# A change to a kernel

A Trainium2 kernel in Tile for eight cores. Each change is traced through the code before it is run; then its result is given, and at the end why.

## The inputs

From the reference program:

~~~python
D_MODEL = 1024
BATCH = 1
SEQ = 512
DEPTH = 2
CHUNK = 64
MIX_WIDTH = D_MODEL
SSM_WIDTH = MIX_WIDTH // 2
SSM_GROUP_CH = 16
SSM_GROUPS = SSM_WIDTH // SSM_GROUP_CH
SSM_STATE = 64
DT_MIN = 1e-3
DT_MAX = 1e-1
ATTN_WIDTH = MIX_WIDTH - SSM_WIDTH
HEAD_DIM = 64
N_HEADS = ATTN_WIDTH // HEAD_DIM
Q_BLOCK = 128
IN_WIDTH = SSM_WIDTH + 3 * ATTN_WIDTH + N_HEADS
PEER_HEADS = 8
PEER_N_KEYS = 128
PEER_EXPERTS = PEER_N_KEYS * PEER_N_KEYS
PEER_TOPK = 16
PEER_QUERY_DIM = 128
PEER_HALF = PEER_QUERY_DIM // 2
PEER_BLOCK = 128
RMS_EPS = 1e-6
kernel_name = "hybrid_s5_fox_peer_trunk"
~~~

The reference program's inputs, by name, type and shape, before any split over the cores:

~~~text
x: bfloat16 [1, 512, 1024]
norm1_g: bfloat16 [2, 1024]
w_in: bfloat16 [2, 1024, 2056]
ssm_lambda_re: bfloat16 [2, 32, 64]
ssm_lambda_im: bfloat16 [2, 32, 64]
ssm_log_dt: bfloat16 [2, 32]
ssm_b_re: bfloat16 [2, 32, 64, 16]
ssm_b_im: bfloat16 [2, 32, 64, 16]
ssm_c_re: bfloat16 [2, 32, 16, 64]
ssm_c_im: bfloat16 [2, 32, 16, 64]
ssm_d: bfloat16 [2, 32, 16]
ssm_w_glu: bfloat16 [2, 512, 512]
ssm_b_glu: bfloat16 [2, 512]
fox_b_f: bfloat16 [2, 8]
g_ssm_out: bfloat16 [2, 512]
g_attn_out: bfloat16 [2, 512]
w_o: bfloat16 [2, 1024, 1024]
norm2_g: bfloat16 [2, 1024]
peer_w_q: bfloat16 [2, 1024, 1024]
peer_keys: bfloat16 [2, 8, 2, 128, 64]
peer_u: bfloat16 [2, 16384, 1024]
peer_v: bfloat16 [2, 16384, 1024]
norm_f: bfloat16 [1024]
~~~

## The kernel

This version passes the check below. Parts that the changes do not touch are left out, as marked.

~~~python
import math
import concourse.bass as bass
from concourse import mybir
F32 = mybir.dt.float32
BF = mybir.dt.bfloat16
U32 = mybir.dt.uint32
ALU = mybir.AluOpType
ACTF = mybir.ActivationFunctionType
AX = mybir.AxisListType
RG = [list(range(8))]
EPS = 1e-6
NEG = -1e30
MAGIC = 12582912.0
TWO_PI_LO = 6.2831850
def input_shard_spec():
    m = ("core_a", "core_b", "hbm")
    return {
        "ssm_lambda_re": (None, m, None),
        "ssm_lambda_im": (None, m, None),
        "ssm_log_dt": (None, m),
        "ssm_b_re": (None, m, None, None),
        "ssm_b_im": (None, m, None, None),
# ... lines 23 to 29 left out
def kernel(tc, ins, outs):
# ... lines 31 to 34 left out
    W, R, EV = {}, {}, {}
    table = [None]
    TAB = {"Exp": "e", "Ln": "e", "Gelu_apprx_tanh": "g", "Tanh": "g", "Sin": "s"}
    def isap(x):
        return hasattr(x, "tensor") and hasattr(x, "partition_size")
    def nm(x):
        return x.tensor.name if isap(x) else x[:].tensor.name
    def free(ap):
        n = 1
        for d in ap.shape[1:]:
            n *= d
        return n
    TICK, T0 = 8192 / 2400.0, 8.8
    cols = {}
    def pe_time(t, c, rows):
        k = int((t + T0) / TICK)
        if cols.get(k - 1, 0.0) < 3060:
            c = c * 1.6
        cols[k] = cols.get(k, 0.0) + c0_(c, k) * rows / 128.0
        return c
    def c0_(c, k):
        return c * (1200.0 if cols.get(k - 1, 0.0) < 3060 else 1950.0)
# ... lines 57 to 96 left out
        def __init__(self, e, name):
            self.e, self.n = e, name
# ... lines 99 to 132 left out
    V, S, G, T = Eng(nc.vector, "DVE"), Eng(nc.scalar, "ACT"), Eng(nc.gpsimd, "POOL"), Eng(nc.tensor, "PE")
    def dma(out_, in_, q="SP"):
        n = free(out_) * out_.shape[0] * 2
        t = clk[q] = clk[q] + 0.5
        for v in (W.get(nm(out_)), R.get(nm(out_))):
            if v and v[1] != "DMA":
                t = max(t, v[0])
        if q == "SP":
            clk[q] = t
        c = n / 340e3 * (2.4 if out_.shape[-1] * 2 < 512 else 1.0)
        clk["DMA"] = max(clk["DMA"], t) + max(0.05, c)
        W[nm(out_)] = (clk["DMA"] + 1.6, "DMA")
        {"SP": nc.sync, "ACT": nc.scalar, "POOL": nc.gpsimd}[q].dma_start(out=out_, in_=in_)
    class Slots:
        def __init__(self, pool, bufs):
            self.p, self.b, self.h = pool, bufs, {}
        def tile(self, shape, dtype, **k):
            t = self.p.tile(shape, dtype, **k)
            h = self.h.setdefault(k.get("tag", k.get("name")), [])
            b = k.get("bufs", self.b)
            h.append(nm(t))
            if len(h) > b:
                o = h[-b - 1]
                u = max(W.get(o, (0.0,))[0], R.get(o, (0.0,))[0])
                R[nm(t)] = (u, "slot")
            return t
    now = [0.0]
    def sig(name, *deps):
        EV[name] = max([now[0]] + [W[nm(x)][0] for x in deps])
    def ready(need):
        t = 0.0
        for x in need or ():
            if isinstance(x, float):
                t -= x
            elif isinstance(x, str):
                if x not in EV:
                    return None
                t = max(t, EV[x])
            else:
                t = max(t, W.get(nm(x), (0.0,))[0])
        return t
# ... lines 174 to 189 left out
    with ExitStack() as es:
        const = es.enter_context(tc.sbuf_pool(name="const", bufs=1))
        wts = Slots(es.enter_context(tc.sbuf_pool(name="wts", bufs=1, reuse_waits="tile")), 1)
        ssm = es.enter_context(tc.sbuf_pool(name="ssm", bufs=1))
        big = Slots(es.enter_context(tc.sbuf_pool(name="big", bufs=1, reuse_waits="tile")), 1)
        work = Slots(es.enter_context(tc.sbuf_pool(name="work", bufs=1, reuse_waits="tile")), 1)
# ... lines 196 to 200 left out
        def mm_t(name="mm"):
            return pmm.tile([128, 512], F32, tag="mm", name=name)
        def mmb_t(name="mmb"):
            return pmm.tile([128, 1024], BF, tag="mm", name=name)
        def po_t(name="po"):
            return ppo.tile([128, 512], F32, tag="po", name=name)
        def tr_t(dtype, name="tr"):
            return ptr.tile([128, 512 if dtype == F32 else 1024], dtype, tag="tr", name=name)
        def ut_t():
            return ptr.tile([128, 1024], BF, tag="utr", name="utr")
        def warm_up(n):
            po = po_t("pwarm")
            for _ in range(n):
                nc.tensor.matmul(po[:], lhsT=identb[:], rhs=identb[:].unsqueeze(1).to_broadcast([128, 4, 128]), start=True, stop=True)
# ... lines 215 to 231 left out
        xs = big.tile([128, 8192], BF, tag="wq", name="xs")
        xnat = xs[:, 0:4096].rearrange("p (t d) -> p t d", t=4)
        RB = work.tile([128, 512], F32, tag="mixed", name="RB")
        preS = ExitStack()
        pre = preS.enter_context(tc.sbuf_pool(name="pre", bufs=1, reuse_waits="tile"))
        grow = const.tile([16, 128], BF, name="grow")
        dma(grow[0:16, :], ins["norm1_g"].rearrange("l (k p) -> (l k) p", p=128), "ACT")
        lam = pre.tile([8, 2, 128], BF, name="lam")
        for c_, nm_ in enumerate(("ssm_lambda_re", "ssm_lambda_im")):
            dma(lam[:, c_, 0:64], ins[nm_].rearrange("l g p -> (l g) p"), "ACT")
        ldt = pre.tile([128, 8], BF, name="ldt")
        dma(ldt[:], ins["ssm_log_dt"][:].rearrange("l g -> (l g)").unsqueeze(0).to_broadcast([128, 8]), "ACT")
        dd = pre.tile([8, 16], BF, name="dd")
# ... lines 245 to 247 left out
        CN = pre.tile([64, 2, 2, 2, 64], BF, name="CN")
        for o_, nm_ in enumerate(("ssm_c_re", "ssm_c_im")):
            dma(CN[:, :, 0, o_, :], ins[nm_].rearrange("l g h p -> (g h) l p"), "POOL")
        X1b = pre.tile([128, 8, 16], BF, name="X1b")
        X2b = pre.tile([128, 8, 16], BF, name="X2b")
# ... lines 253 to 255 left out
        def load_wi(l, dst):
            for c0, off, n, m in ((0, 1024, 64, 64), (64, 2048, 1, 1), (66, 512, 64, 64), (130, 0, 64, 64), (194, 1536, 64, 64)):
                dma(dst[:, :, c0 : c0 + n], ins["w_in"][l, :, bass.ds(pid * m + off, n)].rearrange("(k p) c -> p k c", p=128))
        wraw_ = big.tile([128, 2, 8, 258], BF, tag="actA", name="wraw")
# ... lines 260 to 262 left out
        identf = const.tile([128, 128], F32, name="identf")
        G.memset(identf[:], 1.0)
        G.affine_select(identf[:], identf[:], pattern=[[-1, 128]], compare_op=ALU.is_equal, fill=0.0, base=0, channel_multiplier=1)
        identb = const.tile([128, 128], BF, name="identb")
# ... lines 267 to 269 left out
        neghalf = const.tile([128, 4], F32, name="neghalf")
        G.memset(neghalf[:], -0.5)
        sg = const.tile([128, 1], F32, name="sg")
        G.memset(sg[0:64, :], 1.0)
        G.memset(sg[64:128, :], -1.0)
        ix = const.tile([128, 81], F32, name="ix")
# ... lines 276 to 279 left out
        iota_n = const.tile([128, 128], BF, name="iota_n")
        G.iota(iota_n[:], pattern=[[1, 128]], base=0, **kw)
        iota_4 = const.tile([128, 128, 4], BF, name="iota_4")
        G.iota(iota_4[:], pattern=[[1, 128], [0, 4]], base=0, **kw)
        cmask = const.tile([128, 128], F32, name="cmask")
        G.memset(cmask[:], 0.0)
        G.affine_select(cmask[:], cmask[:], pattern=[[-1, 128]], compare_op=ALU.is_ge, fill=NEG, base=0, channel_multiplier=1)
        ones_c = const.tile([128, 1], F32, name="ones_c")
        G.memset(ones_c[:], 1.0)
        ones_b = const.tile([1, 128], BF, name="ones_b")
        G.memset(ones_b[:], 1.0)
        id2 = const.tile([64, 16], BF, name="id2")
        G.memset(id2[:], 0.0)
        selb = const.tile([128, 2, 32], BF, name="selb")
        G.memset(selb[:], 0.0)
        sel1 = const.tile([128, 16], F32, name="sel1")
        wpl = const.tile([128, 4, 240], BF, name="wpl")
        G.memset(wpl[:], 0.0)
        gains = const.tile([128, 48], F32, name="gains")
        fbf = const.tile([128, 2], F32, name="fbf")
        COS = ssm.tile([128, 8, 64], F32, name="COS")
        SIN = ssm.tile([128, 8, 64], F32, name="SIN")
        DEC = ssm.tile([128, 8], F32, name="DEC")
        MT = ssm.tile([128, 8, 128], F32, name="MT")
        Q1 = ssm.tile([128, 8, 8, 16], F32, name="Q1")
        Q2 = ssm.tile([128, 8, 8, 16], F32, name="Q2")
        WT = ssm.tile([128, 8, 128], F32, name="WT")
        WT2 = ssm.tile([128, 8, 128], F32, name="WT2")
        fb = const.tile([128, 2], BF, name="fb")
        dma(fb[64:65, :], ins["fox_b_f"][:].rearrange("l o -> o l"), "POOL")
        grow2 = const.tile([32, 128], BF, name="grow2")
        ub = [big.tile([128, 2, 1024], BF, tag="hall", bufs=2, name="ub") for _ in range(2)]
        fence_t = const.tile([1, 8], BF, name="fence")
        def fence(x):
            clk["SP"] = max(clk["SP"], W[nm(x)][0])
            dma(fence_t[:], x)
        def load_u(l, e):
            q_ = e % 4
            ub = L[l]["ub"]
            dma(ub[q_ // 2][:, q_ % 2, :], ins["peer_u"][l, 128 * e : 128 * e + 128, :])
            W["u%d_%d" % (l, e)] = W.pop(nm(ub[q_ // 2]))
        L = [dict(ub=ub), dict()]
        for e in range(4):
            load_u(0, e)
        for H in range(2):
            xb = work.tile([32, 1024], BF, tag=("th", "ysb")[H], name="xb")
            dma(xb[:], ins["x"][0, bass.ds(pid * 32 + 256 * H, 32), :])
            xbs.append(xb)
        def rstd_of(ssq, P, n, scale, name):
            t = two.tile([128, 4], F32, tag="rs", bufs=6, name=name)
            V.tensor_scalar(t[0:P, 0:n], ssq, scale, EPS, op0=ALU.mult, op1=ALU.add)
            r = two.tile([128, 4], F32, tag="rs", bufs=6, name=name + "r")
            G.tensor_tensor(r[0:P, 0:n], t[0:P, 0:n], neghalf[0:P, 0:n], op=ALU.pow)
            return r
        def sumsq(src, n, acc=None):
            P = src.shape[0]
            junk = work.tile([128, 1024], BF, tag="junk", name="junk")
            if acc is None:
                acc = two.tile([32, 1], F32, tag="ssq", bufs=6, name="ssq")[:]
            S.activation(junk[0:P, 0:n], src, ACTF.Square, accum_out=acc)
            return acc
        def trans8(src, gcol, hi, lo):
# ... lines 342 to 349 left out
            t = work.tile([128, 8, 32], F32, tag="trt", name="trt")
# ... lines 351 to 354 left out
        def ssm_pre0():
            whi = shared["whi"]
            def split(k0, k1):
                for k in range(k0, k1):
                    V.scalar_tensor_tensor(wlo0[:, k, :], wraw[:, k, :], gains[:, k : k + 1], whi[:, k, :], op0=ALU.mult, op1=ALU.subtract)
            for k in range(8):
                S.activation(whi[:, k, :], wraw[:, k, :], ACTF.Copy, scale=gains[:, k : k + 1])
            dd8 = pre.tile([8, 8, 16], BF, name="dd8")
            V.tensor_copy(dd8[:], dd[:].unsqueeze(1).to_broadcast([8, 8, 16]))
            V.tensor_copy(lam[:, :, 64:128], lam[:, :, 0:64])
            dt = pre.tile([128, 8], F32, name="dt")
# ... lines 366 to 370 left out
            lrli = pre.tile([128, 24], F32, name="lrli")
            V.tensor_copy(lrli[:], pp[:, 0:24])
            lr, li = lrli[:, 0:8], lrli[:, 8:16]
            lrd = pre.tile([128, 8], F32, name="lrd")
            V.tensor_tensor(lrd[:], lr, dt[:], op=ALU.mult)
            tu = pre.tile([128, 8], F32, name="tu")
            V.tensor_tensor(tu[:], li, dt[:], op=ALU.mult)
            V.tensor_scalar(tu[:], tu[:], 1.0 / (2 * math.pi), None, op0=ALU.mult)
            def frac(dst, src, shape, t):
                V.tensor_scalar(t, src, MAGIC, MAGIC, op0=ALU.add, op1=ALU.subtract)
                V.tensor_tensor(dst, src, t, op=ALU.subtract)
            f2 = pre.tile([128, 8], F32, name="f2")
# ... lines 383 to 385 left out
            t8 = pre.tile([128, 8], F32, name="t8")
# ... lines 387 to 390 left out
            ang = pre.tile([128, 2, 8, 81], F32, name="ang")
            def outer(dst, vec, lo, hi):
                n = hi - lo
                V.tensor_tensor(dst, vec.unsqueeze(2).to_broadcast([128, 8, n]), ix[:, lo:hi].unsqueeze(1).to_broadcast([128, 8, n]), op=ALU.mult)
            mag = pre.tile([128, 8, 17], F32, name="mag")
# ... lines 396 to 399 left out
            fr3 = work.tile([128, 8, 81], F32, tag="fw", name="fr3")
# ... lines 401 to 409 left out
        def ssm_prep(l):
# ... lines 411 to 413 left out
            def pt_(shape, name):
                return pre.tile(shape, F32, tag=name, name=name)
# ... lines 416 to 477 left out
            tq = work.tile([128, 4, 8, 16], F32, tag="fw", name="tq")
            SH = [128, 4, 8, 16]
            def pw(t, lo):
                return t[:, :, lo : lo + 8].unsqueeze(3).to_broadcast(SH)
            def hb(t):
                return t.unsqueeze(2).to_broadcast(SH)
            V.tensor_tensor(Vp[:, :, 0:8, :], pw(Pr, 9), hb(Bb1[:]), op=ALU.mult)
            V.tensor_tensor(tq[:], pw(sPi, 9), hb(Bb2[:]), op=ALU.mult)
            V.tensor_tensor(Vp[:, :, 0:8, :], Vp[:, :, 0:8, :], tq[:], op=ALU.subtract)
            q1_, q2_ = Q1[:, ls], Q2[:, ls]
            CT2n = pt_([128, 4, 16], "CT2n")
            V.tensor_scalar(CT2n[:], CT2[:], -1.0, None, op0=ALU.mult)
            tq = work.tile([128, 4, 8, 16], F32, tag="att", name="tq")
            G.tensor_tensor(q1_, pw(Pr, 1), hb(CT1), op=ALU.mult)
            G.tensor_tensor(tq[:], pw(Pi, 1), hb(CT2[:]), op=ALU.mult)
            G.tensor_tensor(q1_, q1_, tq[:], op=ALU.subtract)
            tq2 = work.tile([128, 4, 8, 16], F32, tag="ysb", name="tq2")
            G.tensor_tensor(q2_, pw(Pr, 1), hb(CT2n[:]), op=ALU.mult)
            G.tensor_tensor(tq2[:], pw(Pi, 1), hb(CT1), op=ALU.mult)
            G.tensor_tensor(q2_, q2_, tq2[:], op=ALU.subtract)
            sig("vp%d" % l, Vp)
            yield [Vp]
            pw_ = mm_t("pwT")
            for g in range(4):
                T.transpose(pw_[:, 128 * g : 128 * g + 128], Vp[:, g, 0:8, :].rearrange("p e h -> p (e h)"), identf[:])
            pwv = pw_[:].rearrange("p (g a q) -> p g a q", g=4, a=2)
            S.copy(WT[:, ls, :], pw_[:].rearrange("p (g q) -> p g q", g=4))
            w2 = WT2[:, ls, :].rearrange("p g (a q) -> p g a q", a=2)
            S.copy(w2[:, :, 0, :], pwv[:, :, 1, :])
            S.activation(w2[:, :, 1, :], pwv[:, :, 0, :], ACTF.Copy, scale=-1.0)
            V.tensor_copy(SIN[:, ls, :], ang[:, 0, :, 17:81])
            V.tensor_copy(COS[:, ls, :], ang[:, 1, :, 17:81])
            V.tensor_copy(DEC[:, ls], mag[:, :, 8])
            khl = pre.tile([64, 4, 240], BF, tag="khl", name="khl")
            for gp_ in range(2):
                pk = mm_t("pK")
                for g2 in range(2):
                    g = 2 * gp_ + g2
                    T.matmul(pk[0:64, 240 * g2 : 240 * g2 + 240], lhsT=CT1x[:, g, :], rhs=Vp[:, g].rearrange("p e h -> p (e h)"), start=True, stop=True)
                kv = khl[:, 2 * gp_ : 2 * gp_ + 2, :].rearrange("p g c -> p (g c)")
                S.copy(kv, pk[0:64, 0:480])
                V.tensor_tensor(kv[32:64], pk[32:64, 0:480], kv[32:64], op=ALU.subtract)
            yield [khl]
            pm = mm_t("pmT")
            for g in range(4):
                for s in range(8):
                    T.matmul(pm[:, 128 * g + 16 * s : 128 * g + 16 * s + 16], lhsT=khl[:, g, 16 * (7 - s) : 16 * (15 - s)], rhs=id2[:], start=True, stop=True)
            for g in range(4):
                n = 4 * l + g
                V.scalar_tensor_tensor(MT[:, n, :], identf[:], dcol[:, n : n + 1], pm[:, 128 * g : 128 * g + 128], op0=ALU.mult, op1=ALU.add)
            yield [MT]
            sig("prep%d" % l, WT2)
        hs = []
        for H in range(2):
            hs.append(big.tile([32, 1024], F32, tag="h", bufs=2, name="h"))
        def start():
            ssq = const.tile([128, 4], F32, name="ssq4")
            xT = [big.tile([128, 8, 256], BF, tag="xall", bufs=2, name="xT") for H in range(2)]
            L[0]["x"] = xT
            yield [grow]
            gp = tr_t(BF)
            T.transpose(gp[:, 0:16], grow[:], identb[0:16, 0:16])
            V.tensor_copy(gains[:, 0:16], gp[:, 0:16])
            for t in range(4):
                sumsq(xnat[:, t, :], 1024, ssq[:, t : t + 1])
                p = mmb_t("xt")
                for k in range(8):
                    T.transpose(p[:, 128 * k : 128 * k + 128], xnat[:, t, 128 * k : 128 * k + 128], identb[:])
                (V.tensor_copy if t % 2 else S.copy)(xT[t // 2][:, :, 128 * (t % 2) : 128 * (t % 2) + 128], p[:].rearrange("p (k c) -> p k c", k=8))
                yield None
            shared["whi"] = wts.tile([128, 8, 258], BF, tag="whi", name="whi")
            L[0]["w"] = [shared["whi"], wlo0]
            sig("xT")
            r4 = rstd_of(ssq[:], 128, 4, 1.0 / 1024, "r4")
            rbc = const.tile([128, 4], F32, name="rbc")
            V.tensor_copy(rbc[:], r4[:])
            yield [rbc]
            prb = mm_t("prb")
            for t in range(4):
                T.matmul(prb[:, 128 * t : 128 * t + 128], lhsT=rbc[:, t : t + 1].to_broadcast([128, 128]), rhs=identf[:], start=True, stop=True)
            S.copy(RB[:], prb[:])
            sig("x0", shared["whi"])
        def small():
            yield "x0"
            dma(grow2[0:16, :], ins["norm2_g"].rearrange("l (k p) -> (l k) p", p=128))
            for l in range(2):
                dma(grow2[16 + 8 * l : 20 + 8 * l, :], ins["g_ssm_out"][l].rearrange("(k p) -> k p", p=128))
                dma(grow2[20 + 8 * l : 24 + 8 * l, :], ins["g_attn_out"][l].rearrange("(k p) -> k p", p=128))
            for H in range(2):
                G.tensor_copy(hs[H][:], xbs[H][:])
            V.tensor_reduce(sel1[:], identf[:].rearrange("p (r i) -> p i r", i=16), axis=AX.X, op=ALU.add)
            for jj in range(2):
                V.tensor_copy(selb[:, jj, 16 * jj : 16 * jj + 16], sel1[:])
            yield [grow2]
            gp = tr_t(BF)
            T.transpose(gp[:, 0:32], grow2[:], identb[0:32, 0:32])
            V.tensor_copy(gains[:, 16:48], gp[:, 0:32])
        def loads(l):
            d = L[l]
            if l == 1:
                yield "proj0_1"
                whi = wts.tile([128, 8, 258], BF, tag="whi", name="whi")
                load_wi(1, whi)
                d["w"] = [whi]
                yield "psc0_1"
            def keys():
                kn = two.tile([128, 8, 2, 64], BF, tag="ur", name="kn")
                dma(kn[:], ins["peer_keys"][l].rearrange("h a n d -> n h a d"))
                kbd = wts.tile([128, 8, 2, 128], BF, tag="kbd", name="kbd")
                d["kbd"] = kbd
                G.memset(kbd[:], 0.0)
                yield [kn]
                pk = ut_t()
                for hh in range(8):
                    T.transpose(pk[:, 128 * hh : 128 * hh + 128], kn[:, hh].rearrange("n a d -> n (a d)"), identb[:])
                pkv = pk[:].rearrange("p (h n) -> p h n", h=8)
                V.tensor_copy(kbd[0:64, :, 0, :], pkv[0:64])
                S.copy(kbd[64:128, :, 1, :], pkv[64:128])
            d["wglu"] = wts.tile([128, 4, 512], BF, tag="wglu", name="wglu")
            dma(d["wglu"][:], ins["ssm_w_glu"][l].rearrange("(k p) c -> p k c", p=128))
            d["bglu"] = wts.tile([1, 512], BF, tag="bglu", name="bglu")
            dma(d["bglu"][:], ins["ssm_b_glu"][l].unsqueeze(0))
            sig("wglu%d" % l, d["wglu"], d["bglu"])
            if l == 1:
                yield from keys()
                yield "c0_3"
                yield "x1_0"
                fence(d["x"][0][0:1, 0, 0, 0:8])
            d["wo"] = big.tile([128, 8, 1024], BF, tag="wo", name="wo")
            for k in range(8):
                dma(d["wo"][:, k, :], ins["w_o"][l, 128 * k : 128 * k + 128, :])
                yield [d["wo"]] if k % 2 else None
            sig("wo%d" % l, d["wo"])
            if l == 0:
                yield "pt0_1"
                yield from keys()
            d["wq"] = big.tile([128, 8, 1024], BF, tag="wq", name="wq")
            for k in range(8):
                dma(d["wq"][:, k, :], ins["peer_w_q"][l, 128 * k : 128 * k + 128, :])
                yield [d["wq"]] if k % 2 else None
            sig("loads%d" % l, d["wq"])
        def uload():
            yield "u0_1"
            L[1]["ub"] = [big.tile([128, 2, 1024], BF, tag="hall", bufs=2, name="ub") for _ in range(2)]
            for e in range(4):
                load_u(1, e)
            sig("ub1")
        def utrans(l):
            d = L[l]
            d["UT"] = []
            if l == 1:
                yield "ub1"
            ub = d["ub"]
            for e in range(16):
                if l == 1:
                    yield "v0_3_%d" % (e // 2)
                ev = "uld%d_%d" % (l, e)
                EV[ev] = W["u%d_%d" % (l, e)][0]
                yield ev
                urv = ub[e % 4 // 2][:, e % 2, :]
                pu = ut_t() if e % (3 - l) == 0 else mmb_t("utr") if l else ppo.tile([128, 1024], BF, tag="po", name="utr")
                for k in range(8):
                    T.transpose(pu[:, 128 * k : 128 * k + 128], urv[:, 128 * k : 128 * k + 128], identb[:])
                if e < 12:
                    load_u(l, e + 4)
                ut = uv_.tile([128, 8, 128], BF, tag="uv", name="ut")
                utv = ut[:].rearrange("p k c -> p (k c)")
                if l == 1 and e % 2:
                    V.tensor_copy(utv, pu[:])
                else:
                    S.copy(utv, pu[:])
                d["UT"].append(ut)
                sig("ut%d_%d" % (l, e), ut)
                yield [d["UT"][max(0, e - 2)]]
            sig("ut%d" % l)
        def norm1(l, H):
            d = L[l]
            yield "h%d_%d" % (l, H)
            h = hs[H]
            r = rstd_of(sumsq(h[:], 1024), 32, 1, 1.0 / 1024, "r1")
            yield [r]
            xn = work.tile([32, 1024], F32, tag="fw", name="xn")
            V.tensor_scalar(xn[:], h[:], r[0:32, 0:1], None, op0=ALU.mult)
            yield [xn]
            xh = work.tile([128, 8, 32], BF, tag="xh", name="xh")
            trans8(xn, 8 * l, xh[:], None)
            xa = big.tile([128, 8, 8, 32], BF, tag="xall", bufs=2, name="xa")
            gather([xa], [xh], ["R p k t -> S p R k t"], "repeat")
            d.setdefault("x", []).append(xa)
            sig("x%d_%d" % (l, H), xa)
        def mixer(l, H):
            d = L[l]
            if l == 0:
                yield "x0"
            else:
                yield "x1_%d" % H
            if H == 1:
                yield "mix%d_0" % l if l else "proj0_0"
                if l == 0:
                    yield "proj0_0"
                    yield "ps0_0"
            W = d["w"]
            nA = len(W)
            xx = d["x"][H]
            c_ = slice(256 * H, 256 * H + 256)
            def xm(k):
                return xx[:, k, :] if l == 0 else xx[:, :, k, :]
            if H == 0:
                d["kaug"] = work.tile([65, 512], F32, tag="kaug", name="kaug")
                d["vaug"] = work.tile([128, 4, 129], BF, tag="vaug", name="vaug")
                d["Zall"] = work.tile([128, 4, 64], F32, tag="Zall", name="Zall")
                G.memset(d["vaug"][:, :, 64:65], 1.0)
            kaug, vaug, Zall = d["kaug"], d["vaug"], d["Zall"]
            def proj(dst, c0, c1, parts=None):
                i = 8 * (parts[0] if parts else 0)
                for a in parts or range(nA):
                    for k in range(8):
                        T.matmul(dst, lhsT=W[a][:, k, c0:c1], rhs=xm(k), start=(i == 0), stop=(i == 8 * nA - 1))
                        i += 1
            def scaled(dst, src, P0, P1, eng=None):
                if l == 0:
                    V.tensor_tensor(dst, src, RB[P0:P1, c_], op=ALU.mult)
                else:
                    S.copy(dst, src)
            pkf = mm_t("pkf")
            split = l == 0 and H == 0
            if split:
                pqu, pvt = mm_t("pqu"), mm_t("pvt")
                three = ((pkf[0:65, 0:256], 0, 65), (pqu[:, 0:256], 66, 194), (pvt[0:64, 0:256], 194, 258))
                for t_ in three:
                    proj(*t_, parts=[0])
                yield "wlo"
                for t_ in three:
                    proj(*t_, parts=[1])
                yield None
            else:
                proj(pkf[0:65, 0:256], 0, 65)
            early = l == 0 and H == 1
            if early:
                fw = work.tile([128, 2, 256], F32, tag="sc", name="fw")
                fw2 = work.tile([128, 256], F32, tag="ain", name="fw2")
                qaug = work.tile([65, 256], F32, tag="trt", name="qaug")
                utf, vtf = [two.tile([64, 256], F32, tag="c2", bufs=2, name=n_) for n_ in ("utf", "vtf")]
                uhl = work.tile([128, 256], BF, tag="mhl", name="uhl")
            else:
                fw = work.tile([128, 4, 256], F32, tag="fw", name="fw")
                qaug = work.tile([65, 256], F32, tag="qaug", name="qaug")
                utf = work.tile([64, 256], F32, tag="utf", name="utf")
                vtf = work.tile([64, 256], F32, tag="vtf", name="vtf")
                uhl = work.tile([128, 256], BF, tag="uhl", name="uhl")
            fa, fm = [fw[64:65, q_, :] for q_ in range(2)]
            fr_ = fw2[64:65, :] if early else fw[64:65, 2, :]
            fsrc = pkf[64:65, 0:256]
            if l == 0:
                V.tensor_tensor(fr_, fsrc, RB[64:65, c_], op=ALU.mult)
                fsrc = fr_
            S.preload_act_table_set("natural_log_exp_and_others")
            S.activation(fa, fsrc, ACTF.Abs, bias=fbf[64:65, l : l + 1])
            V.tensor_scalar(fm, fsrc, fbf[64:65, l : l + 1], 0.0, op0=ALU.add, op1=ALU.min)
            S.activation(fa, fa, ACTF.Exp, scale=-1.0)
            S.activation(fa, fa, ACTF.Ln, bias=1.0)
            scaled(kaug[0:64, c_], pkf[0:64, 0:256], 0, 64)
            V.tensor_tensor(fa, fa, fm, op=ALU.subtract)
            init = 0.0 if H == 0 else kaug[64:65, 255:256]
            V.tensor_tensor_scan(kaug[64:65, c_], ones_c[64:65, 0:1].to_broadcast([1, 256]), fa, init, op0=ALU.mult, op1=ALU.add)
            yield None
            if not split:
                pqu = mm_t("pqu")
                proj(pqu[:, 0:256], 66, 194)
            V.memset(qaug[64:65, :], 8.0)
            scaled(utf[:, :], pqu[64:128, 0:256], 64, 128)
            scaled(qaug[0:64, :], pqu[0:64, 0:256], 0, 64)
            S.copy(uhl[0:64, :], utf[:, :])
            V.tensor_tensor(uhl[64:128, :], utf[:, :], uhl[0:64, :], op=ALU.subtract)
            yield None
            if not split:
                pvt = mm_t("pvt")
                proj(pvt[0:64, 0:256], 194, 258)
            scaled(vtf[:, :], pvt[0:64, 0:256], 0, 64)
            sig("proj%d_%d" % (l, H))
            Ps = []
            def scores():
                for jj in range(2):
                    n = 128 * (2 * H + jj + 1)
                    ps = mm_t("ps")
                    T.matmul(ps[:, 0:n], lhsT=qaug[:, 128 * jj : 128 * jj + 128], rhs=kaug[:, 0:n], start=True, stop=True)
                    V.tensor_tensor(ps[:, n - 128 : n], ps[:, n - 128 : n], cmask[:], op=ALU.add)
                    mx = two.tile([128, 1], F32, tag="mx", name="mx")
                    V.tensor_reduce(mx[:], ps[:, 0:n], axis=AX.X, op=ALU.max)
                    nb = two.tile([128, 1], F32, tag="nb", name="nb")
                    V.tensor_scalar(nb[:], mx[:], -0.125, None, op0=ALU.mult)
                    P = xs[:, 512 * jj : 512 * jj + 512] if early else two.tile([128, 512], BF, tag="P", name="P")
                    S.activation(P[:, 0:n], ps[:, 0:n], ACTF.Exp, bias=nb[:, 0:1], scale=0.125)
                    Ps.append(P)
                sig("ps%d_%d" % (l, H))
            if early:
                yield [kaug, qaug]
                scores()
            yield [uhl, vtf] + (["mix0_0"] if early else [])
            pu_ = mm_t("puc")
            uv = uhl[:, :].rearrange("p (c s) -> p s c", s=8)
            for g in range(4):
                for s in range(8):
                    T.matmul(pu_[:, 32 * g : 32 * g + 32], lhsT=wpl[:, g, 112 - 16 * s : 240 - 16 * s], rhs=uv[:, s, :], start=(s == 0), stop=(s == 7))
            Uc = work.tile([128, 4, 32], F32, tag="Uc", name="Uc")
            S.copy(Uc[:].rearrange("p g c -> p (g c)"), pu_[:, 0:128])
            pv = tr_t(F32)
            for j in range(2):
                T.transpose(pv[:, 64 * j : 64 * j + 64], vtf[:, 128 * j : 128 * j + 128], identf[0:64, 0:64])
            pvv = pv[:, 0:128].rearrange("p (j c) -> p j c", j=2)
            va = vaug[:, 2 * H : 2 * H + 2, :]
            S.copy(va[:, :, 0:64], pvv)
            V.tensor_tensor(va[:, :, 65:129], pvv, va[:, :, 0:64], op=ALU.subtract)
            if not early:
                yield [kaug, qaug]
                scores()
            yield [Uc, "prep%d" % l]
            px = mm_t("px")
            for g in range(4):
                n = 4 * l + g
                T.matmul(px[:, 32 * g : 32 * g + 32], lhsT=WT[:, n, :], rhs=Uc[:, g, :], start=True, stop=True)
                T.matmul(px[:, 128 + 32 * g : 160 + 32 * g], lhsT=WT2[:, n, :], rhs=Uc[:, g, :], start=True, stop=True)
            cs = slice(32 * H, 32 * H + 32)
            Z = work.tile([128, 4, 32], F32, tag="Z", name="Z")
            Z2 = work.tile([128, 4, 32], F32, tag="Z2", name="Z2")
            ls = slice(4 * l, 4 * l + 4)
            pxv = px[:, 0:256].rearrange("p (a g c) -> p a g c", a=2, g=4)
            V.tensor_tensor(Z[:], pxv[:, 0], COS[:, ls, cs], op=ALU.mult)
            V.tensor_tensor(Z2[:], pxv[:, 1], SIN[:, ls, cs], op=ALU.mult)
            V.tensor_tensor(Z[:], Z[:], Z2[:], op=ALU.add)
            for g in range(4):
                n = 4 * l + g
                init = 0.0 if H == 0 else Zall[:, g, 31:32]
                V.tensor_tensor_scan(Zall[:, g, cs], DEC[:, n : n + 1].to_broadcast([128, 32]), Z[:, g, :], init, op0=ALU.mult, op1=ALU.add)
            ZC = work.tile([128, 4, 32], F32, tag="ZC", name="ZC")
            ZS = work.tile([128, 4, 32], F32, tag="ZS", name="ZS")
            if H == 0:
                G.memset(ZC[:, :, 0:1], 0.0)
                G.memset(ZS[:, :, 0:1], 0.0)
            o0 = 1 - H
            a0, a1 = (0, 31) if H == 0 else (31, 63)
            V.tensor_tensor(ZC[:, :, o0:32], Zall[:, :, a0:a1], COS[:, ls, a0:a1], op=ALU.mult)
            V.tensor_tensor(ZS[:, :, o0:32], Zall[:, :, a0:a1], SIN[:, ls, a0:a1], op=ALU.mult)
            yield Ps
            PT = work.tile([128, 4, 256], BF, tag="PT", name="PT")
            for jj in range(2):
                j = 2 * H + jj
                pt = mmb_t("pt")
                for kt in range(j + 1):
                    T.transpose(pt[:, 128 * kt : 128 * kt + 128], Ps[jj][:, 128 * kt : 128 * kt + 128], identb[:])
                V.tensor_copy(PT[:, 0 : j + 1, 128 * jj : 128 * jj + 128], pt[:, 0 : 128 * (j + 1)].rearrange("p (k q) -> p k q", q=128))
            sig("pt%d_%d" % (l, H))
            yield [ZC, ZS, MT, Q2]
            py = mm_t("py")
            for g in range(4):
                n = 4 * l + g
                o_ = py[0:32, 128 * g : 128 * g + 128]
                T.matmul(o_, lhsT=Uc[:, g, :], rhs=MT[:, n, :], start=True, stop=False)
                T.matmul(o_, lhsT=ZC[:, g, :], rhs=Q1[:, n].rearrange("p s h -> p (s h)"), start=False, stop=False)
                T.matmul(o_, lhsT=ZS[:, g, :], rhs=Q2[:, n].rearrange("p s h -> p (s h)"), start=False, stop=True)
            ysb = work.tile([32, 8, 64], F32, tag="ysb", name="ysb")
            S.activation(ysb[:].rearrange("p s (g h) -> p g s h", g=4), py[0:32, :].rearrange("p (g s h) -> p g s h", g=4, s=8), ACTF.Gelu_apprx_tanh)
            yield [PT]
            att = work.tile([32, 8, 64], F32, tag="att", name="att")
            for jj in range(2):
                j = 2 * H + jj
                po = mm_t("pav")
                pov = po[0:32, 0:260].rearrange("p (s c) -> p s c", s=4)
                for s4 in range(4):
                    for kt in range(j + 1):
                        lt = PT[:, kt, 128 * jj + 32 * s4 : 128 * jj + 32 * s4 + 32]
                        T.matmul(pov[:, s4, 0:65], lhsT=lt, rhs=vaug[:, kt, 0:65], start=(kt == 0), stop=False)
                        T.matmul(pov[:, s4, 0:64], lhsT=lt, rhs=vaug[:, kt, 65:129], start=False, stop=(kt == j))
                rz = two.tile([32, 4, 1], F32, tag="rz", name="rz")
                V.reciprocal(rz[:], pov[:, :, 64:65])
                V.tensor_tensor(att[:, 4 * jj : 4 * jj + 4, :], pov[:, :, 0:64], rz[:].to_broadcast([32, 4, 64]), op=ALU.mult)
            ain = work.tile([32, 8, 64], F32, tag="ain", name="ain")
            sin_ = work.tile([32, 8, 64], F32, tag="sin", name="sin")
            gather([sin_, ain], [ysb, att], ["R (S q) s f -> S (q s) R f", "R t S f -> S t R f"])
            d["in%d" % H] = (sin_, ain)
            sig("mix%d_%d" % (l, H))
            sig("a2a%d_%d" % (l, H), ain, sin_)
        def token(l, H):
            d = L[l]
            hl = l == 0
            yield "a2a%d_%d" % (l, H)
            if H == 1:
                yield "tok%d_0" % l
            h = hs[H]
            sin_, ain = d["in%d" % H]
            gv = sin_[:].rearrange("p R f -> p (R f)")
            av = ain[:].rearrange("p R f -> p (R f)")
            pg = tr_t(F32)
            for k in range(4):
                T.transpose(pg[:, 32 * k : 32 * k + 32], gv[:, 128 * k : 128 * k + 128], identf[0:32, 0:32])
            ghl = work.tile([128, 2, 128], BF, tag="ghl", name="ghl")
            S.copy(ghl[:, 0], pg[:, 0:128])
            if hl:
                V.tensor_tensor(ghl[:, 1], pg[:, 0:128], ghl[:, 0], op=ALU.subtract)
            ra = rstd_of(sumsq(av, 512), 32, 1, 1.0 / 512, "ra")
            mixed = work.tile([32, 1024], F32, tag="mixed", name="mixed")
# ... lines 879 to 886 left out
            th = work.tile([32, 512], F32, tag="th", name="th")
# ... lines 888 to 892 left out
            mhl = work.tile([128, 8, 2, 32], BF, tag="mhl", name="mhl")
# ... lines 894 to 910 left out
            hn = work.tile([32, 1024], F32, tag="mixed", name="hn")
            V.tensor_scalar(hn[:], h[:], r2[0:32, 0:1], None, op0=ALU.mult)
            yield [hn]
            hh_ = work.tile([128, 8, 32], BF, tag="hh", name="hh")
            hlo = work.tile([128, 8, 32], BF, tag="hlo", name="hlo") if hl else None
# ... lines 916 to 918 left out
            hall = big.tile([128, 8, 8, 32], BF, tag="hall", bufs=2, name="hall")
# ... lines 920 to 923 left out
            qhl = work.tile([128, 2, 8, 32], BF, tag="qhl", name="qhl")
# ... lines 925 to 936 left out
        def router(l, H):
# ... lines 938 to 948 left out
                    T.matmul(psc[32 * hg : 32 * hg + 32, 256 * h2_ : 256 * h2_ + 256], lhsT=qhl[:, a, hh, :], rhs=d["kbd"][:, hh].rearrange("p a n -> p (a n)"), start=(a == 0), stop=(a == nA - 1), tile_position=(0, 32 * hg))
            sc_ = work.tile([128, 4, 128], F32, tag="sc", name="sc")
            S.copy(sc_[:].rearrange("p r n -> p (r n)"), psc[:])
            top = work.tile([128, 4, 16], F32, tag="top", name="top")
            tix = work.tile([128, 4, 16], U32, tag="tix", name="tix")
            sig("psc%d_%d" % (l, H))
            for qq in range(0, 4, 2):
                qs = (qq, qq + 1)
                s2 = [two.tile([128, 128], F32, tag="c2", name="s2") for q_ in qs]
# ... lines 958 to 969 left out
            tixf = work.tile([128, 4, 16], BF, tag="tixf", name="tixf")
            V.tensor_copy(tixf[:], tix[:])
            cand = work.tile([128, 2, 16, 16], F32, tag="sc", name="cand")
# ... lines 973 to 975 left out
            best = work.tile([128, 2, 16], F32, tag="best", name="best")
            pos = work.tile([128, 2, 16], U32, tag="pos", name="pos")
            cq = [cand[:, q_].rearrange("p i j -> p (i j)") for q_ in range(2)]
            c2 = [two.tile([128, 256], F32, tag="c2", bufs=2, name="c2") for q_ in range(2)]
# ... lines 980 to 991 left out
            D = work.tile([128, 3, 2, 16], BF, tag="D", name="D")
            ex = work.tile([128, 2, 16], F32, tag="ex", name="ex")
# ... lines 994 to 996 left out
            em = work.tile([128, 2, 16], F32, tag="em", name="em")
# ... lines 998 to 1000 left out
            es_ = work.tile([128, 2, 1], F32, tag="es", name="es")
# ... lines 1002 to 1004 left out
            pij = work.tile([128, 2, 2, 16], U32, tag="pij", name="pij")
            V.tensor_scalar(pij[:, 0], pos[:], 4, None, op0=ALU.logical_shift_right)
            V.tensor_scalar(pij[:, 1], pos[:], 15, None, op0=ALU.bitwise_and)
            pijf = work.tile([128, 2, 2, 16], BF, tag="pijf", name="pijf")
            V.tensor_copy(pijf[:], pij[:])
            txv = tixf[:].rearrange("p (h a) i -> p h a i", a=2)
            for a in range(2):
                eq = two.tile([128, 2, 16, 16], BF, tag="c2", bufs=2, name="eq")
# ... lines 1013 to 1024 left out
            DT = work.tile([128, 3, 32], BF, tag="DT%d" % H, name="DT")
# ... lines 1026 to 1029 left out
        def prep1():
            yield "mix0_1"
            yield from ssm_prep(1)
            preS.close()
            lateP["p"] = es.enter_context(tc.sbuf_pool(name="late", bufs=2, reuse_waits="tile"))
            sig("late")
        def u_stage(l, H):
# ... lines 1037 to 1041 left out
            act = big.tile([128, 16, 256], BF, tag="actA" if H == 0 else "wq", name="act")
# ... lines 1043 to 1045 left out
            for e in range(16):
# ... lines 1047 to 1053 left out
                if e % 2 == 1:
                    S.activation(act[:, e - 1 : e + 1, :].rearrange("p e t -> p (e t)"), pa[:], ACTF.Gelu_apprx_tanh)
                    if H == 1:
                        for e2 in (e - 1, e):
                            vt = uv_.tile([128, 1024], BF, tag="uv", name="vt")
# ... lines 1059 to 1062 left out
        def g_stage(l):
# ... lines 1064 to 1067 left out
            for j in range(4):
                H = j // 2
# ... lines 1070 to 1073 left out
                DT = d["DT%d" % H]
                if l == 1 and j == 0:
                    yield "proj1_1"
                    gs, gr = [big.tile([128, 8, 16, 16], BF, tag="xall", bufs=2, name=n_)[:] for n_ in ("gs", "gr")]
                else:
                    if gbuf is None:
                        yield "tok%d_1" % l
                        gbuf = big.tile([128, 4, 8, 16, 16], BF, tag="wo", name="gbuf")
                    gs, gr = gbuf[:, j % 2], gbuf[:, 2 + j % 2]
                for b4 in range(4):
                    t_ = 16 * (j % 2) + 4 * b4
                    A = late.tile([128, 128, 4], BF, tag="A", name="A")
                    B = late.tile([128, 128, 4], BF, tag="B", name="B")
# ... lines 1087 to 1100 left out
        def c_stage(l):
            d = L[l]
            for j in range(4):
                H = j // 2
# ... lines 1105 to 1109 left out
                cf = lateP["p"].tile([128, 16, 8, 16], BF, tag="cf", bufs=2, name="cf")
# ... lines 1111 to 1115 left out
        def v_stage(l):
            d = L[l]
            yield "u%d_1" % l
            for j in range(4):
# ... lines 1120 to 1125 left out
                if l == 1 and j == 3:
                    d["pr3"] = []
                    for hf, pp_ in ((0, po1), (1, po2)):
# ... lines 1129 to 1132 left out
                        pa_ = lateP["p"].tile([128, 512], BF, tag=("part", "A")[hf], bufs=1 + hf, name="part")
                        S.copy(pa_[:, 0:256], pp_[:, 0:256])
                        V.tensor_copy(pa_[:, 256:512], pp_[:, 256:512])
                        pr = lateP["p"].tile([128, 512], BF, tag=("pr", "B")[hf], name="pr")
# ... lines 1137 to 1147 left out
                part = lateP["p"].tile([128, 1024], BF, tag="part", bufs=1, name="part")
# ... lines 1149 to 1151 left out
                pr = lateP["p"].tile([128, 1024], BF, tag="pr", name="pr")
# ... lines 1153 to 1177 left out
        def final(H):
            if H == 0:
                yield "rt1_1"
                shared["nfb"] = work.tile([32, 1024], BF, tag="sc", name="nfb")
# ... lines 1182 to 1189 left out
            fo = work.tile([32, 1024], BF, tag="mixed" if H else "th", name="fo")
            V.scalar_tensor_tensor(fo[:], h[:], r[0:32, 0:1], nfb[:], op0=ALU.mult, op1=ALU.mult)
            fall = big.tile([32, 8, 1024], BF, tag="wq" if H else "wo", name="fall")
            gather([fall], [fo], ["R p d -> S p R d"], "repeat")
            yield [fall]
            nc.sync.dma_start(out=out[0, 256 * H : 256 * H + 256].rearrange("(R r) d -> r R d", r=32), in_=fall[:])
        def prep0():
            V.tensor_tensor(id2[0:16, :], identb[0:16, 0:16], identb[0:16, 0:16], op=ALU.mult)
            V.tensor_copy(id2[32:48, :], identb[32:48, 32:48])
            for g in range(4):
                V.tensor_tensor(wpl[:, g, 112:128], identf[:, 16 * g : 16 * g + 16], identf[:, 64 + 16 * g : 80 + 16 * g], op=ALU.add)
            yield "xT"
            yield [lam, ldt, dd, wraw]
            yield from ssm_pre0()
            sig("pre0")
            yield [CN, X1b, X2b]
            yield from ssm_prep(0)
        with tc.manual_schedule(engines={mybir.EngineType.PE, mybir.EngineType.Activation, mybir.EngineType.DVE, mybir.EngineType.SP}):
            gens = [start(), prep0(), uload(), prep1(), small(), loads(0)]
            for l in range(2):
                if l == 1:
# ... lines 1211 to 1218 left out
~~~

## The check

Each version is built for the chip and then run in the instruction-level simulator with its race detector on. The run must end, and the outputs must be finite and agree with the reference within bounds. A version can fail by a data race, a semaphore race, a deadlock, NaN or inf, wrong values, a read of memory that it has not written, or a refusal by the build. The simulator fills memory that was never written with NaN and refuses most reads of bytes that still belong to an earlier tile. Tile gives a tile its slot at its first write; tiles of one tag take their slots in the order in which the code first writes them, while other ready work may be reordered; a deadlock over slots is found when the kernel is built.

## Change 1, to the kernel above

~~~diff
--- before.py
+++ after.py
@@ -675,7 +675,7 @@
                 yield "mix%d_0" % l if l else "proj0_0"
                 if l == 0:
                     yield "proj0_0"
-                    yield "ps0_0"
+                    yield "prep0"
             W = d["w"]
             nA = len(W)
             xx = d["x"][H]
~~~

### Trace

1. The diff has one hunk, in `mixer(l, H)`, branch `H == 1`, `l == 0`: `yield "ps0_0"` becomes `yield "prep0"`. No tile, shape, tag, bank or semaphore is edited. What changes is the point where mixer(0,1) enters the hand-scheduled instruction order. It touches, through that order, the tags `ain`, `sc`, `trt`, `mhl`, `c2`, `mixed`, the tile `kaug` and the PSUM tag `mm`.

2. Does an event named "prep0" exist? `sig("prep%d" % l, WT2)` closes `ssm_prep(l)`, and `prep0()` runs `yield from ssm_prep(0)`. mixer(0,0) already waits on the same name at `yield [Uc, "prep%d" % l]`. The name is valid.

3. Can "prep0" wait on mixer(0,1)? `prep0()` waits on "xT", on `[lam, ldt, dd, wraw]`, on `[CN, X1b, X2b]`, and in the printed end of `ssm_prep` on Vp, khl and MT. None of the printed waits comes from mixer(0,1). Conversely `loads(0)` waits "pt0_1", `loads(1)` waits "proj0_1" and `prep1()` waits "mix0_1"; these are only delayed. No event cycle appears in the printed lines.

4. Was "ps0_0" protecting data? If prep0 is signalled first, H=1 may enter before the H=0 scores. `scores()` for H=0 reads `kaug[:, 0:n]` with n = 128, then 256. H=1 writes `kaug[0:64, c_]` and `kaug[64:65, c_]` with c_ = 256:512. Those columns are disjoint. The scan seed `kaug[64:65, 255:256]` is written in the first trip, before `sig("proj%d_%d")`, and "proj0_0" is still awaited. Closed.

5. Does the early softmax buffer clash? For early, `P = xs[:, 512 * jj : 512 * jj + 512]`, while H=0 takes `two.tile` with tag "P". The xs readers are the transposes and sumsq of `start()`, all before `sig("xT")`. The next owner of tag wq in `loads(0)` comes after "pt0_1", where the P of H=1 was last read. Closed.

6. Can PSUM tag mm be exhausted across the new interleave? In early mode pkf is matmul'd and last read before one `yield None`; pqu and pvt likewise each fall inside one block, and each ps inside `scores()`. pwT, pK and pmT in prep are also consumed before the next yield. The three tiles held over `yield "wlo"` belong to H=0 and end before "proj0_0". No held bank remains.

7. Later entry matters for single-slot work tags. fw2 takes tag `ain`, which H=0 fills by `gather([sin_, ain], ...)`. If that gather came first, fw2's DVE write would wait for token(0,0) readers standing later on DVE, which would be a deadlock. After prep0, mixer(0,0) still passes `yield Ps`, `yield [ZC, ZS, MT, Q2]` and `yield [PT]`. ZC and ZS are the end of a DVE chain of three elementwise operations, four scans and two products, so a window exists in which H=1, waiting on nothing more, can enter. fw2 has all its readers in that first block, so ain afterwards has a releasable slot. `run` is left out, so its choice is not provable here.

8. RB has tag `mixed`, as has token's `mixed`. H=1 reads RB for fr_, kaug, utf, qaug and vtf over three blocks separated only by `yield None`. token(0,0) waits "a2a0_0", which carries the times of ain and sin_ after the exchange. Two immediate yields should end before that. The same margin covers qaug on `trt`, whose last reader is H=1's `scores()` after `yield [kaug, qaug]`.

9. uhl on `mhl` and utf, vtf on `c2` are read after H=1's wait on "mix0_0", not on the exchange. token(0,0)'s mhl and the router's c2 tiles stand behind "a2a0_0" or later. Old and new text share that wait, and the readers directly follow it.

10. Data order itself stays with Tile's tracked dependencies: all reads name the same tiles as before. Uninitialised reads do not arise, since gains, RB, whi and wlo0 were used by the first half before "proj0_0".

11. Weighing: the only real risk is a slot cycle on `ain`, `mixed` or `trt` if H=1 is entered too late. The riskiest access is the write of fr_ into tag `ain`; the waits `yield [ZC, ZS, MT, Q2]` and `yield [PT]` ahead of the gather make it likely to come first. The forecast is a pass with a later, possibly slower second half.

Verdict before the run: it passes the check (chance of passing: 83 in 100).

### Result

The version passed the check.

## Why change 1 passed

A near version deadlocked:

~~~text
concourse.bass_interp.DeadlockException: Deadlock detected!
Tile kbd_2121 (needed by I-2122, InstMemset from kernel.py::131) is waiting for a slot of tag 'kbd' (without tag= or offset=, a tile's tag is its name) of pool 'wts' (bufs=1); all of that tag's slots are held by kbd_1117.
Tile vaug_2772 (needed by I-2774, InstMemset from kernel.py::131) is waiting for a slot of tag 'vaug' (without tag= or offset=, a tile's tag is its name) of pool 'work' (bufs=1); all of that tag's slots are held by vaug_376.
Tile fw2_895 (needed by I-900, InstTensorTensor from kernel.py::131) is waiting for a slot of tag 'ain' of pool 'work' (bufs=1); all of that tag's slots are held by ain_869.
[cut]
~~~

From that version to this one:

~~~diff
--- before.py
+++ after.py
@@ -676,5 +676,5 @@
                 if l == 0:
                     yield "proj0_0"
-                    yield "mix0_0"
+                    yield "prep0"
             W = d["w"]
             nA = len(W)
~~~

The easiest place to break is the slot of tag `ain` in `work` (one slot), which early H=1's `fw2` shares with mixer(0,0)'s `ain`. Written first, `fw2` need not wait for the readers of `ain`.

"prep0" gives room for that. Mixer(0,0) needs the same event at `yield [Uc, "prep%d" % l]`, and then passes `yield Ps`, `yield [ZC, ZS, MT, Q2]` and `yield [PT]` before `gather([sin_, ain], ...)`. Once "x0" and "proj0_0" are signalled, H=1 waits for no event but "prep0" before it writes `fr_`, and every reader of it (`fa` on ACT, `fm` on DVE) is in that same block, so the slot frees for `ain`.

The near version entered on "mix0_0", signalled after that gather. Its message says `fw2_895` waits for `ain`, held by `ain_869`. Token(0,0) reads `ain` in `sumsq(av, 512)` on ACT. Likely the cycle closes because ACT and DVE are in `manual_schedule`, and H=1's Abs, which needs `fr_`, stands ahead of that read on ACT; the message names no reader. The `kbd` and `vaug` entries are likely downstream.

The deciding rule, first writes in code order and a held slot freed only after its readers, is Tile's: the check states the order of first writes, and the message shows a first write waiting for a held slot. The original "ps0_0" also precedes the gather. `run` is left out, so the exact interleave rests on the pass.

On a chip. No chip run of this version is shown, and a pass in the simulator leaves that open.

The trace in hindsight. The forecast was right. Step 7 decided it: it named `fw2` on `ain`, the deadlock if the gather came first, and the yields that leave room. Its chain of three elementwise operations, four scans and two products recounts correctly.

Step 9 is false: "utf, vtf on `c2` are read after H=1's wait on "mix0_0"". `utf` is last read by `V.tensor_tensor(uhl[64:128, :], utf[:, :], ...)`, before that wait; only `uhl` and `vtf` are read after it.

Step 7's "token(0,0) readers standing later on DVE" rested on left-out lines; the printed reader is `sumsq` on ACT. Step 8's "should end before that" was a guess about `run`. Step 10 is loose on `gains`: no line of `mixer` reads it; `ssm_pre0` reads it to make `whi` and `wlo0`. The result settles for this build the doubts on `ain`, `mixed` and `trt`.

To carry over. When an entry event in a hand-ordered schedule moves, find each single-slot tag the delayed block borrows and check that its first write still precedes the other owner's first write, whose readers come later on the same engines.
